# A change to a kernel

A Trainium2 kernel in Tile. Each change is traced through the code before it is run; then its result is given, and at the end why.

## The inputs

From the reference program:

~~~python
D_MODEL = 1024
BATCH = 1
SEQ = 512
DEPTH = 2
MEM_LEN = 256
HEAD_DIM = 64
N_CONV_GROUPS = 6
CONV_CH = N_CONV_GROUPS * HEAD_DIM
CONV_WIDTH = 31
N_Q_HEADS = 6
N_KV_HEADS = 2
SWA_Q = N_Q_HEADS * HEAD_DIM
SWA_KV = N_KV_HEADS * HEAD_DIM
WINDOW = 128
BLOCK = 128
N_MEM_HEADS = 4
MEM_W = N_MEM_HEADS * HEAD_DIM
D_MIX = CONV_CH + SWA_Q + MEM_W
D_IN = 2 * CONV_CH + SWA_Q + 2 * SWA_KV + MEM_W
D_FF = 2816
ROPE_THETA = 10000.0
EPS = 1e-6
kernel_name = "hymba_style_conformer_swa_memory_macaron"
_drawn_inputs = setup_inputs
def setup_inputs(seed: int = 0) -> dict:
    key = jax.random.key(seed)
    ks = iter(jax.random.split(key, 32))
    f32 = jnp.float32
    def w(shape, fan_in):
        return jax.random.normal(next(ks), shape, f32) * (fan_in ** -0.5)
    def gain(shape):
        return 1.0 + 0.02 * jax.random.normal(next(ks), shape, f32)
    def bias(shape):
        return 0.02 * jax.random.normal(next(ks), shape, f32)
    L = DEPTH
    x = jax.random.normal(next(ks), (BATCH, SEQ, D_MODEL), f32)
    mem = jax.random.normal(next(ks), (BATCH, MEM_LEN, D_MODEL), f32)
    positions = jnp.broadcast_to(jnp.arange(SEQ, dtype=jnp.int32)[None, :], (BATCH, SEQ))
    return {
        "x": x,
        "mem": mem,
        "positions": positions,
        "ffn1_norm": gain((L, D_MODEL)),
        "ffn1_w1": w((L, D_MODEL, D_FF), D_MODEL),
        "ffn1_w3": w((L, D_MODEL, D_FF), D_MODEL),
        "ffn1_w2": w((L, D_FF, D_MODEL), D_FF),
        "mix_norm": gain((L, D_MODEL)),
        "w_in": w((L, D_MODEL, D_IN), D_MODEL),
        "conv_w": w((L, CONV_WIDTH, CONV_CH), CONV_WIDTH),
        "conv_b": bias((L, CONV_CH)),
        "conv_ln_g": gain((L, CONV_CH)),
        "conv_ln_b": bias((L, CONV_CH)),
        "swa_q_norm": gain((L, HEAD_DIM)),
        "swa_k_norm": gain((L, HEAD_DIM)),
        "swa_sinks": jax.random.normal(next(ks), (L, N_Q_HEADS), f32),
        "mem_norm": gain((L, D_MODEL)),
        "w_mem_kv": w((L, D_MODEL, 2 * MEM_W), D_MODEL),
        "mem_q_norm": gain((L, HEAD_DIM)),
        "mem_k_norm": gain((L, HEAD_DIM)),
        "w_out": w((L, D_MIX, D_MODEL), D_MIX),
        "ffn2_norm": gain((L, D_MODEL)),
        "ffn2_w1": w((L, D_MODEL, D_FF), D_MODEL),
        "ffn2_w3": w((L, D_MODEL, D_FF), D_MODEL),
        "ffn2_w2": w((L, D_FF, D_MODEL), D_FF),
        "final_norm": gain((L, D_MODEL)),
    }
def setup_inputs(seed=0):
    import zlib
    import numpy as np
    out = dict(_drawn_inputs(seed))
    spreads = {}
    factors = {'ffn1_norm': 4.298,
     'mix_norm': 4.484,
     'conv_ln_g': 4.572,
     'conv_ln_b': 5.1,
     'swa_q_norm': 8.0,
     'swa_k_norm': 8.0,
     'swa_sinks': 27.8,
     'mem_norm': 8.0,
     'mem_q_norm': 8.0,
     'mem_k_norm': 8.0,
     'ffn2_norm': 5.182,
     'conv_b': 2.765}
    for name, (base, spread) in spreads.items():
        noise = np.random.default_rng([zlib.crc32(name.encode()), seed]).standard_normal(out[name].shape)
        drawn = base * np.exp(spread * noise) if base else spread * noise
        out[name] = __import__('jax').numpy.asarray(drawn.astype(out[name].dtype))
    for name, factor in factors.items():
        out[name] = (out[name] * factor).astype(out[name].dtype)
    return out
~~~

## The kernel

This version passes the check below. Parts that the changes do not touch are left out, as marked.

~~~python
import math
from contextlib import ExitStack, nullcontext
import numpy as np
import concourse.bass as bass
import concourse.tile as tile
from concourse import mybir
from concourse._compat import with_exitstack
F32 = mybir.dt.float32
F32R = mybir.dt.float32r
I32 = mybir.dt.int32
AF = mybir.ActivationFunctionType
ALU = mybir.AluOpType
AX = mybir.AxisListType
ALL = slice(None)
P = 128
D = 1024
S = 512
L = 2
MEM = 256
KD = D // P
NT = S // P
FF = 2816
NF = FF // P
QUARTERS = ((0, 6), (6, 6), (12, 6), (18, 4))
CC = 3
TAPS = 31
PAD = TAPS - 1
CCH = 384
NH = 6
NM = 4
HD = 64
EPS = 1e-6
NEG = -1e30
HEADS = (0, 3, 1, 4, 2, 5)
N_FFN1, N_MIX, N_FFN2, N_FIN, N_MEM = range(5)
UNIT = 1024
NC_SMALL = CC * TAPS + 3 * CC
ROW = 4 * HD + NH
PI2 = 2.0 * math.pi
MAGIC = 12582912.0
EARLY = 48
ORDER = "c00 c01 q0 c10 q1 c11 Q0 q2 q3 Q1 c20 c21 Q2 v0 Q3 v1 V0 V1 g0 v2 V2 g1 v3 V3 a t0 t1 t2 s"
def cut(v, bits):
    m, e = math.frexp(v)
    return math.ldexp(math.floor(m * 2**bits), e - bits)
def parts(v):
    a = cut(v, 12)
    b = cut(v - a, 12)
    return a, b, float(np.float32(v - a - b))
@with_exitstack
def trunk(ctx: ExitStack, tc: tile.TileContext, xT, memT, pos, w1a, w3a, w2a, w1b, w3b, w2b,
          wconv, wqk, wvm, wmem, wout, gains, small, rows, consts, out):
    nc = tc.nc
    V, G, A, T = nc.vector, nc.gpsimd, nc.scalar, nc.tensor
    const = ctx.enter_context(tc.tile_pool(name="const", bufs=1))
    res = ctx.enter_context(tc.tile_pool(name="res", bufs=1))
    wst = ctx.enter_context(tc.tile_pool(name="wst", bufs=4))
    gp = ctx.enter_context(tc.tile_pool(name="gp", bufs=4))
    tmp = ctx.enter_context(tc.tile_pool(name="tmp", bufs=4))
    sml = ctx.enter_context(tc.tile_pool(name="sml", bufs=4))
    ps_mm = ctx.enter_context(tc.tile_pool(name="ps_mm", bufs=3, space=bass.MemoryType.PSUM))
    ps_ax = ctx.enter_context(tc.tile_pool(name="ps_ax", bufs=2, space=bass.MemoryType.PSUM))
    turn, tail = [0], [None]
    def queued():
        return tc.issue_after(tail[0].ins)
    def mm():
        turn[0] += 1
        return bank([P, S], "mm" if turn[0] % 4 else "cf")
    def bank(shape, tag):
        if tag == "mm":
            return ps_mm.tile(shape, F32, tag=tag, name=tag)
        return ps_ax.tile(shape, F32, tag=tag, name=tag, bufs=1 if tag == "cf" else 2)
    def tm(name, tag="t", bufs=None):
        return tmp.tile([P, S], F32, tag=tag, name=name, **({"bufs": bufs} if bufs else {}))
    def sm(n, name, tag="s", bufs=9):
        return sml.tile([P, 8], F32, tag=tag, name=name, bufs=bufs)[:, 0:n]
    def raw_tile(src, cols):
        raw = wst.tile([P, UNIT], F32, tag="raw", name="raw", bufs=3)
        nc.sync.dma_start(raw[:, 0:cols], src)
        return raw
    h = res.tile([P, KD, S], F32, name="h")
    gn = const.tile([P, L, 5, KD], F32, name="gn")
    nc.sync.dma_start(gn, gains)
    first = []
    for w in (w1a, w3a):
        first.append(wst.tile([P, UNIT], F32, tag="raw", name="raw", bufs=3))
# ... lines 87 to 94 left out
    cst = const.tile([P, P + 256 + 32], F32, name="cst")
# ... lines 96 to 99 left out
    par = const.tile([P, L, NC_SMALL], F32, name="par")
    nc.sync.dma_start(par, small)
    rw = const.tile([P, L, ROW], F32, name="rw")
    nc.sync.dma_start(rw, rows)
    posi = const.tile([P, NT], I32, name="posi")
    nc.sync.dma_start(posi, pos)
    onesq = const.tile([P, P], F32, name="onesq")
    V.memset(onesq, 1.0)
    nhalf = const.tile([P, 8], F32, name="nhalf")
    V.memset(nhalf, -0.5)
    ypad = const.tile([P, CC, PAD + S], F32, name="ypad")
# ... lines 111 to 113 left out
    nsink = const.tile([P, L, NH], F32, name="nsink")
    V.tensor_scalar(out=nsink, in0=rw[:, :, 4 * HD : 4 * HD + NH], scalar1=-1.0, scalar2=None, op0=ALU.mult)
    def split(hi, lo, x, on):
        A.activation(hi, x, AF.Copy)
        on.tensor_tensor(out=lo, in0=x, in1=hi.bitcast(F32), op=ALU.subtract)
    def split_by_dma(hi, lo, x, src):
        A.activation(hi, x, AF.Copy)
        A.activation(lo, x, AF.Copy, scale=-1.0)
        G.dma_start(lo, src, accum_op=ALU.add)
    def split_scaled(hi, lo, x, col):
        A.activation(hi, x, AF.Copy, scale=col)
        V.scalar_tensor_tensor(out=lo, in0=x, scalar=col, in1=hi.bitcast(F32), op0=ALU.mult, op1=ALU.subtract)
    def pair():
        return (wst.tile([P, UNIT], F32R, tag="whi", name="whi"), wst.tile([P, UNIT], F32R, tag="wlo", name="wlo"))
    def weights(src, cols, on, own=None):
        hi, lo = own or pair()
        if first:
            raw = first.pop(0)
            for c in halves:
                split(hi[:, c], lo[:, c], raw[:, c], V)
            return hi, lo
        raw = raw_tile(src, cols)
        if on is G:
            split_by_dma(hi[:, 0:cols], lo[:, 0:cols], raw[:, 0:cols], src)
        else:
            split(hi[:, 0:cols], lo[:, 0:cols], raw[:, 0:cols], on)
        return hi, lo
    def mm3(ps, a, b, first, last, **more):
        T.matmul(ps, a[0], b[0], start=first, stop=False, **more)
        T.matmul(ps, a[0], b[1], start=False, stop=False, **more)
        tail[0] = T.matmul(ps, a[1], b[0], start=False, stop=last, **more)
    def at(p, *idx):
        return tuple(x[idx] for x in p)
    def blk(k, n=P):
        return slice(k * n, (k + 1) * n)
    def project(ps, w, x):
        for k in range(KD):
            mm3(ps, at(w, ALL, blk(k)), at(x, ALL, k, ALL), k == 0, k == KD - 1)
    def rsq(v, n):
        r = sm(n, f"rsq{n}")
        G.tensor_tensor(out=r, in0=v, in1=nhalf[:, 0:n], op=ALU.pow)
        return r
    def col_sums(st, tag="cf"):
        ss = bank([P, 4], tag)
        for i, x in enumerate(st.sums):
            for t in range(st.n // P):
                tail[0] = T.matmul(ss[:, t : t + 1], x[:, blk(t)], onec, start=i == t == 0, stop=i == len(st.sums) - 1, skip_group_check=True)
        return ss
    def rms_cols(st, width, tag="cf"):
        ss, n = col_sums(st, tag), st.n // P
        v = sm(n, f"ms{n}")
        V.tensor_scalar(out=v, in0=ss[:, 0:n], scalar1=1.0 / width, scalar2=EPS, op0=ALU.mult, op1=ALU.add)
        return rsq(v, n)
    def spread(r):
        pr = bank([P, S], "pt")
        for t in range(NT):
            tail[0] = T.matmul(pr[:, blk(t)], r[:, t : t + 1].to_broadcast([P, P]), ident, start=True, stop=True)
        return pr
    def kept(pr, tag, on=A):
        R = res.tile([P, S], F32, tag=tag, name=tag)
        if on is A:
            A.activation(R, pr, AF.Copy)
        else:
            on.tensor_copy(R, pr)
        return R
    class Stat:
        def __init__(self, tag, n=S, on=None):
            self.sums, self.tag, self.n, self.on = [], tag, n, on
        def square(self, out, src, scale):
            if self.on:
                self.on.tensor_tensor(out=out, in0=src, in1=src, op=ALU.mult)
            else:
                A.activation(out, src, AF.Square, scale=scale)
        def add(self, src, scale=1.0, last=False):
            if not self.sums:
                self.sums.append(res.tile([P, S], F32, tag=self.tag, name=self.tag)[:, 0 : self.n])
                self.square(self.sums[0], src, scale)
                return
            sq = tm("sq", "sq", 2)[:, 0 : self.n]
            self.square(sq, src, scale)
            if last:
                self.sums.append(sq)
            else:
                V.tensor_tensor(out=self.sums[0], in0=self.sums[0], in1=sq, op=ALU.add)
    def operand():
        return (res.tile([P, KD, S], F32R, tag="xhi", name="xhi"), res.tile([P, KD, S], F32R, tag="xlo", name="xlo"))
    class Next:
        def __init__(self, gain, *stats):
            self.x, self.gain, self.stats = operand(), gain, stats
        def __call__(self, d):
            split_scaled(self.x[0][:, d, :], self.x[1][:, d, :], h[:, d, :], self.gain[:, d : d + 1])
            for s, scale in self.stats:
                s.add(h[:, d, :], 1.0 if scale is None else scale[:, d : d + 1])
    QW = 512
    QT = 256
    PLAIN = 4
    def normed(gain, R):
        n = [gp.tile([P, 2, S], F32, tag=("ghi", "glo")[i % 2], name="n") for i in range(KD // 2)]
        for k in range(KD):
            V.scalar_tensor_tensor(out=n[k // 2][:, k % 2], in0=h[:, k, :], scalar=gain[:, k : k + 1], in1=R, op0=ALU.mult, op1=ALU.mult)
        return n
    class Seven:
        def __init__(self, n):
            self.n = n
            self.m = {}
        def quarter(self, half, i, t):
            return self.n[2 * half + i][:, :, blk(t, QT)]
        def first(self):
            near = (res.tile([P, 3, 4, QT], F32R, tag="nsh", name="mh"), res.tile([P, 3, 4, QT], F32R, tag="nsl", name="ml"))
            for i, j in enumerate((1, 2, 6)):
                self.m[j] = at(near, ALL, i)
            self.plain(1, 0, 0)
            self.plain(2, 1, 0)
            f = self.sum((0, 1), (1, 1), ALU.subtract)
            self.sum(f, (0, 0), ALU.subtract, f)
            self.cut(6, f)
        def sum(self, a, b, op, out=None):
            out = tmp.tile([P, UNIT], F32, tag="g", name="msum", bufs=2) if out is None else out
            for i in range(2):
                z = out[:, blk(i, 512)].rearrange("p (k t) -> p k t", k=2)
                V.tensor_tensor(out=z, in0=self.quarter(a[0], i, a[1]) if isinstance(a, tuple) else z, in1=self.quarter(b[0], i, b[1]), op=op)
            return out
        def plain(self, j, half, t):
            for i in range(2):
                hi, lo = at(self.m[j], ALL, blk(i, 2))
                split(hi, lo, self.quarter(half, i, t), V)
        def cut(self, j, f):
            hi, lo = (x.rearrange("p k t -> p (k t)") for x in self.m[j])
            split(hi, lo, f, V)
        def rest(self):
            far = tuple(x.rearrange("p k (u t) -> p (k u) t", t=QT) for x in operand())
            for i, j in enumerate((3, 5, 7, 4)):
                self.m[j] = at(far, ALL, blk(i, 4))
            self.plain(3, 1, 1)
            self.cut(5, self.sum((0, 0), (0, 1), ALU.subtract))
            f = self.sum((1, 1), (0, 1), ALU.subtract)
            self.cut(7, f)
            self.sum(f, (0, 0), ALU.add, f)
            self.sum(f, (1, 0), ALU.subtract, f)
            self.cut(4, f)
    def gated_pair():
        return (gp.tile([P, 2, S], F32R, tag="ghi", name="ghi"), gp.tile([P, 2, S], F32R, tag="glo", name="glo"))
    def gated():
        p = gated_pair()
        return [at(p, ALL, i, ALL) for i in range(2)]
    def unit(x):
        p = pair()
        split(p[0], p[1], x, V)
        return p
    def up_pair(l, w13, f, M):
        raw = [raw_tile(w13[i][l, f], D) for i in range(2)]
        X = []
        for i in range(2):
            x = wst.tile([P, UNIT], F32, tag="aux", name="wsum", bufs=3)
# ... lines 268 to 270 left out
        z = wst.tile([P, UNIT], F32, tag="raw", name="raw", bufs=3)
# ... lines 272 to 275 left out
        x0, x1 = blk(0, QT), blk(1, QT)
        def product(ps, w, half, j, first=False):
            for k in range(4):
                mm3(ps, at(w, ALL, blk(4 * half + k)), at(M.m[j], ALL, k), first and k == 0, k == 3, skip_group_check=True)
        u, g = (tmp.tile([P, 2, S], F32, tag=t, name=t, bufs=n) for t, n in (("u", 1), ("g", 2)))
        part = [tm("part", "sq", 2) for _ in range(2)]
        to = (u, g)
        def add(out, a, b):
            V.tensor_tensor(out=out, in0=a, in1=b, op=ALU.add)
# ... lines 285 to 310 left out
        V.tensor_tensor(out=g, in0=g, in1=u, op=ALU.mult)
# ... lines 312 to 316 left out
    def ffn(l, w13, w2, x, sums, factors, last, at_product, aside=None):
        def up(f, i):
            ps = bank([P, S], "po" if 2 * f + i in (3, 4) else "mm")
            project(ps, weights(w13[i][l, f], 1024, V if f == 0 or f < 3 and l == 0 and w13[0] is w1a else G), x)
            return ps
        def gate(pp, R, u, g, hi, lo):
            V.tensor_tensor(out=u, in0=pp[0], in1=R, op=ALU.mult)
            A.activation(u, u, AF.Silu)
            V.tensor_tensor(out=g, in0=pp[1], in1=R, op=ALU.mult)
            V.tensor_tensor(out=g, in0=g, in1=u, op=ALU.mult)
            split(hi, lo, g, V)
# ... lines 328 to 338 left out
        M = Seven(normed(gain, R))
        with queued():
            for f in range(0, PLAIN, 2):
                u, v = (tmp.tile([P, 2, S], F32, tag=t, name=t, bufs=n) for t, n in (("u", 1), ("g", 2)))
# ... lines 343 to 350 left out
        for q, (f0, nf) in enumerate(QUARTERS):
# ... lines 352 to 355 left out
            begun = []
            def begin(d):
                w = weights(w2[l, d, :, f0 * P : (f0 + nf) * P], nf * P, V)
                ps = bank([P, S], "mm")
                for j in range(nf - 2):
                    mm3(ps, at(w, ALL, blk(j)), g[f0 + j], j == 0, False)
                begun.append((ps, w))
            for d in range(KD):
# ... lines 364 to 370 left out
                if not ahead:
                    last(d)
            if aside and not q:
                aside(added)
    cs = const.tile([P, NT, 32], F32, name="cs")
    sn = const.tile([P, NT, 32], F32, name="sn")
    def rope_tables():
# ... lines 378 to 380 left out
        def rnd(dst, src, mul):
            V.tensor_scalar(out=dst, in0=src, scalar1=mul, scalar2=MAGIC, op0=ALU.mult, op1=ALU.add)
            V.tensor_scalar(out=dst, in0=dst, scalar1=-MAGIC, scalar2=None, op0=ALU.add)
        def mad(dst, x, c, y):
            V.scalar_tensor_tensor(out=dst, in0=x, scalar=c, in1=y, op0=ALU.mult, op1=ALU.add)
        pf = sm(NT, "pf")
        V.tensor_copy(pf, posi)
        V.tensor_tensor(out=ang, in0=invf.unsqueeze(1).to_broadcast(n), in1=pf.unsqueeze(2).to_broadcast(n), op=ALU.mult)
        C = parts(PI2)
# ... lines 390 to 396 left out
        for x, unit in ((a0, 4096.0), (a1, 4096.0 * 1024.0)):
            Q = parts(math.fmod(unit, PI2))
# ... lines 399 to 406 left out
        def fold(dst, shift):
            V.tensor_scalar(out=dst, in0=r, scalar1=shift, scalar2=None, op0=ALU.add)
            rnd(k, dst, 1.0 / PI2)
            for c in C:
                mad(dst, k, -c, dst)
            V.tensor_scalar(out=dst, in0=dst, scalar1=3.1415925, scalar2=-3.1415925, op0=ALU.min, op1=ALU.max)
        fold(q, 0.0)
        fold(z, math.pi / 2)
        A.activation(sn, q, AF.Sin)
        A.activation(cs, z, AF.Sin)
    mT = res.tile([P, 2, MEM], F32, name="mT")
    mvn = res.tile([P, 2, NM, HD + 1], F32, name="mvn")
    G.memset(mvn[:, :, :, HD : HD + 1], 1.0)
    maskr = res.tile([P, P + 256], F32R, name="maskr")
    A.activation(maskr[:, 0:P], cst[:, 0:P], AF.Copy)
    A.activation(maskr[:, P : P + 256], cst[:, P : P + 256], AF.Copy, scale=-1.0)
    identr, maskr = maskr[:, 0:P], maskr[:, P : P + 256]
    rmem = const.tile([P, 2], F32, name="rmem")
    def heads(x):
        return x.rearrange("p (h e) -> p h e", e=HD)
    def head_scale(ps, col, n, out=None):
        sq = tm("hsq", "sq", 2)[:, 0 : n * HD]
        A.activation(sq, ps, AF.Square, scale=col)
        ss, v = sm(n, f"hs{n}"), sm(n, f"hv{n}")
        V.tensor_reduce(out=ss, in_=heads(sq), axis=AX.X, op=ALU.add)
        V.tensor_scalar(out=v, in0=ss, scalar1=1.0 / HD, scalar2=EPS, op0=ALU.mult, op1=ALU.add)
        if out is None:
            return rsq(v, n)
        G.tensor_tensor(out=out, in0=v, in1=nhalf[:, 0:n], op=ALU.pow)
    def per_head(x, r, n):
        V.tensor_tensor(out=heads(x), in0=heads(x), in1=r.unsqueeze(2).to_broadcast([P, n, HD]), op=ALU.mult)
    def row(l, i):
        return rw[:, l, i * HD : (i + 1) * HD]
    cg = res.tile([P, NT, 2, 2, 32], F32, name="cg")
    sg = res.tile([P, NT, 2, 2, 32], F32, name="sg")
    gmem = const.tile([P, HD], F32, name="gmem")
    def tables(l):
        n = [P, NT, 2, 32]
        for i in range(2):
            g = row(l, i).rearrange("p (s e) -> p s e", s=2)
            V.tensor_tensor(out=cg[:, :, i], in0=cs.unsqueeze(2).to_broadcast(n), in1=g.unsqueeze(1).to_broadcast(n), op=ALU.mult)
            for half, sign in ((0, -1.0), (1, 1.0)):
                V.scalar_tensor_tensor(out=sg[:, :, i, half], in0=sn, scalar=sign,
                                       in1=g[:, 1 - half : 2 - half, :].to_broadcast([P, NT, 32]), op0=ALU.mult, op1=ALU.mult)
        V.tensor_tensor(out=gmem, in0=row(l, 2), in1=row(l, 3), op=ALU.mult)
    def to_columns(dst, src, n, tag="pt"):
        pt = bank([P, n, P], tag)
        for c in range(n):
            tail[0] = T.transpose(pt[:, c, :], src[:, blk(c)], ident)
        if dst is not None:
            A.activation(dst, pt[:, 0 : dst.shape[1], :], AF.Copy)
        return pt
    def memory(l):
        st = Stat("st", MEM) if l == 0 else None
        pp = [bank([P, S], "cf"), bank([P, S], "mm")]
        for i in range(2):
            raw = raw_tile(memT[:, 4 * i : 4 * i + 4, :], 1024)
# ... lines 464 to 469 left out
            for n in range(2):
                w = weights(wmem[l, 2 * i + n], 1024, V)
                for t in range(2):
                    for j in range(2):
                        k = 2 * n + j
                        mm3(pp[t], at(m, ALL, slice(k * MEM + t * P, k * MEM + t * P + P)), at(w, ALL, blk(j, 512)),
                            not i and not k, i == 1 and k == 3)
        if st:
            V.tensor_copy(rmem, rms_cols(st, D, "mm"))
        for t in range(2):
            A.activation(mvn[:, t, :, 0:HD], heads(pp[t][:, 256:512]), AF.Copy, scale=rmem[:, t : t + 1])
            q = ypad[:, 2, PAD:][:, blk(t, 256)]
            A.activation(q, pp[t][:, 0:256], AF.Copy, scale=rmem[:, t : t + 1])
            r = head_scale(pp[t][:, 0:256], rmem[:, t : t + 1], NM)
            per_head(q, r, NM)
            V.tensor_tensor(out=heads(q), in0=heads(q), in1=gmem.unsqueeze(1).to_broadcast([P, NM, HD]), op=ALU.mult)
            A.activation(mT[:, :, blk(t)], to_columns(None, q, 2, "mm"), AF.Copy, scale=HD**-0.5)
    def prepare(l, after):
        with tc.issue_after(after.ins):
            if l == 0:
                rope_tables()
            tables(l)
        memory(l)
    def mixer(l, x, st, last):
        o = CC * TAPS
        conv_w = par[:, l, 0:o].rearrange("p (c j) -> p c j", c=CC)
        conv_b, ln_g, ln_b = (par[:, l, o + i * CC : o + (i + 1) * CC] for i in range(3))
        sink = rw[:, l, 4 * HD : 4 * HD + NH]
        here = res.tile([P, 3 * 1024], F32, tag="nsh", name="here")
        there = res.tile([P, 3 * 1024], F32, tag="nsl", name="there")
        qT = here[:, 0:1536].rearrange("p (c s) -> p c s", c=CC)
        kT = here[:, 1536:2048]
        vn = here[:, 2048 : 2048 + NT * 2 * (HD + 1)].rearrange("p (t i e) -> p t i e", t=NT, i=2)
        qmT = there[:, 0:1024].rearrange("p (i s) -> p i s", i=2)
        cv = there[:, 1024:2560].rearrange("p (c s) -> p c s", c=CC)
        G.memset(vn[:, :, :, HD : HD + 1], 1.0)
        scratch = [wst.tile([P, UNIT], F32, tag="aux", name=f"aux{i}", bufs=3) for i in range(3)]
        uu = tmp.tile([P, 2, S], F32, tag="u", name="uu", bufs=1)
        query = [tmp.tile([P, 2, S], F32, tag="g", name="query", bufs=2) for _ in range(2)]
        rings = {"pr": [uu[:, 0], uu[:, 1], tm("pr", "pr", 1)], "ptb": [scratch[0][:, blk(i, S)] for i in range(2)],
                 "yn": [scratch[1][:, blk(i, CCH)] for i in range(2)], "cv": [scratch[2][:, blk(i, S)] for i in range(2)]}
        def ring(name):
            r = rings[name]
            r.append(r.pop(0))
            return r[-1]
        R, rc = None, const.tile([P, NT], F32, tag="rc", name="rc")
        ww = {}
        def spare():
            return tuple(z.rearrange("p i s -> p (i s)") for z in gated_pair())
        biased, raised = {}, {}
        def conv_half(c, i):
            nonlocal R
            ps = mm()
            with queued():
                project(ps, weights(wconv[l, c, i], 1024, V if c + i < 2 else G), x)
            if c == 0:
                with queued():
                    if i == 0:
                        V.tensor_copy(rc, rms_cols(st, D))
                    else:
                        R = kept(spread(rc), "R", V)
            halves.append((c, i, ps))
            while halves and R is not None:
                gate(*halves.pop(0))
        halves = []
        def gate(c, i, ps):
            u = ypad[:, c, PAD:]
            if not i:
                V.tensor_tensor(out=u, in0=ps, in1=R, op=ALU.mult)
                return
            s = ring("cv")
            V.tensor_tensor(out=s, in0=ps, in1=R, op=ALU.mult)
            A.activation(s, s, AF.Sigmoid)
            V.tensor_tensor(out=u, in0=u, in1=s, op=ALU.mult)
        rq = const.tile([P, NT, 8], F32, tag="rq", name="rq")
        rm = const.tile([P, NT, NM], F32, tag="rm", name="rm")
        def queries(t):
            if not t:
                ww["q"] = [weights(wqk[l, i], 1024, G, spare()) for i in range(4)]
            ps = mm()
            with queued():
                for k in range(KD):
                    mm3(ps, at(x, ALL, k, blk(t)), at(ww["q"][k // 2], ALL, blk(k % 2, 512)), k == 0, k == KD - 1)
            q, q2 = query[t // 2][:, t % 2], uu[:, t % 2]
            A.activation(q, ps, AF.Copy, scale=rc[:, t : t + 1])
            head_scale(ps, rc[:, t : t + 1], 8, rq[:, t, :])
            qv, q2v = (z.rearrange("p (h s e) -> p h s e", s=2, e=32) for z in (q, q2))
            for i, (h0, n) in enumerate(((0, NH), (NH, 2))):
                for half in range(2):
                    G.tensor_tensor(out=q2v[:, h0 : h0 + n, half, :], in0=qv[:, h0 : h0 + n, 1 - half, :],
                                    in1=sg[:, t, i, half].unsqueeze(1).to_broadcast([P, n, 32]), op=ALU.mult)
            for i, (h0, n) in enumerate(((0, NH), (NH, 2))):
                z = heads(q)[:, h0 : h0 + n, :]
                V.tensor_tensor(out=z, in0=z, in1=cg[:, t, i].rearrange("p s e -> p (s e)").unsqueeze(1).to_broadcast([P, n, HD]),
                                op=ALU.mult)
            V.tensor_tensor(out=q, in0=q, in1=q2, op=ALU.add)
            per_head(q[:, CCH:], rq[:, t, NH:], 2)
        def query_columns(t):
            with queued():
                pt = to_columns(qT[:, :, blk(t)], query[t // 2][:, t % 2], 4)
            A.activation(kT[:, blk(t)], pt[:, CC, :], AF.Copy, scale=HD**-0.5)
        def values(t):
            if not t:
                ww["v"] = [weights(wvm[l, i], 768, V if i < 2 else G, spare()) for i in range(4)]
            ps = mm() if t < 2 else bank([P, S], "po")
            with queued():
                for k in range(KD):
                    mm3(ps[:, 0:CCH], at(x, ALL, k, blk(t)), at(ww["v"][k // 2], ALL, blk(k % 2, CCH)), k == 0, k == KD - 1)
            A.activation(vn[:, t, :, 0:HD], heads(ps[:, 256:CCH]), AF.Copy, scale=rc[:, t : t + 1])
            q = scratch[0][:, blk(t, 256)]
            A.activation(q, ps[:, 0:256], AF.Copy, scale=rc[:, t : t + 1])
            head_scale(ps[:, 0:256], rc[:, t : t + 1], NM, rm[:, t, :])
        def value_columns(t):
            with queued():
                to_columns(qmT[:, :, blk(t)], scratch[0][:, blk(t, 256)], 2)
        yy, y = [], []
        nmw, esw = (const.tile([P, NT, 2, CC], F32, tag=t, name=t) for t in ("nmw", "esw"))
        nmr = const.tile([P, NT, 2, 2], F32, tag="nmr", name="nmr")
        by_half = lambda z: z.rearrange("p (c i) -> p i c", i=2)
        sinks, nsinks = by_half(sink), by_half(nsink[:, l, :])
        def scored(kind, pairs):
            n = len(pairs)
            b, c = pairs[0]
            W = P if kind == "w" and not b else 2 * P
            pp = [mm()[:, 0 : n * W].rearrange("p (n k) -> p n k", n=n) for _ in range(2)]
            masked = kind == "w"
            with queued():
                if masked:
                    for ps in pp:
                        T.matmul(ps, identr, maskr[:, 256 - W : 256].unsqueeze(1).to_broadcast([P, n, W]), start=True, stop=False,
                                 skip_group_check=True)
                for z, (b, c) in enumerate(pairs):
                    for i in range(2):
                        e = blk(i, HD)
                        q, k = (qT[e, c, blk(b)], kT[e, (b + 1) * P - W : (b + 1) * P]) if masked else (qmT[e, c, blk(b)], mT[e, c, :])
                        tail[0] = T.matmul(pp[i][:, z, :], q, k, start=not masked, stop=True, skip_group_check=True)
            b, c = pairs[0]
            if not masked:
                for i in range(2):
                    V.tensor_reduce(out=nmr[:, b, i], in_=pp[i], axis=AX.X, op=ALU.max)
                biased[len(biased)] = V.scalar_tensor_tensor(out=nmr[:, b], in0=nmr[:, b], scalar=-1.0, in1=by_half(rm[:, b, :]),
                                                             op0=ALU.mult, op1=ALU.mult)
                return pp, W
            if n == 2 and c == 2:
                at_ = lambda x: x[:, b : b + 2, :, 2]
                each = lambda x, i: x[:, b : b + 2, i, 2]
                per = lambda x: x[:, :, 2].unsqueeze(1).to_broadcast([P, 2, 2])
                rr = rq[:, b : b + 2, 4:NH]
            else:
                at_ = lambda x: x[:, b, :, c : c + n]
                each = lambda x, i: x[:, b, i, c : c + n]
                per = lambda x: x[:, :, c : c + n]
                rr = by_half(rq[:, b, 0:NH])[:, :, c : c + n]
            for i in range(2):
                V.tensor_reduce(out=each(nmw, i), in_=pp[i], axis=AX.X, op=ALU.max)
            V.scalar_tensor_tensor(out=at_(nmw), in0=at_(nmw), scalar=-1.0, in1=rr, op0=ALU.mult, op1=ALU.mult)
            biased[len(biased)] = V.tensor_tensor(out=at_(nmw), in0=at_(nmw), in1=per(nsinks), op=ALU.min)
            G.tensor_tensor(out=at_(esw), in0=at_(nmw), in1=per(sinks), op=ALU.add)
            return pp, W
        def turned(kind, b, c, scores, W):
            pr = ring("pr").rearrange("p (i k) -> p i k", i=2)
            nm, rr = (nmw, rq) if kind == "w" else (nmr, rm)
            for i in range(2):
                n = 2 * c + i
                raised[kind, b] = A.activation(pr[:, i, 0:W], scores[i], AF.Exp, bias=nm[:, b, i, c : c + 1], scale=rr[:, b, n : n + 1])
            nk = W // P
            pt = bank([P, 2, 2, P], "pt")
            with queued():
                for i in range(2):
                    for j in range(nk):
                        tail[0] = T.transpose(pt[:, i, j, :], pr[:, i, blk(j)], ident)
            ptb = ring("ptb").rearrange("p (i j q) -> p i j q", i=2, j=2)
            A.activation(ptb[:, :, 0:nk, :], pt[:, :, 0:nk, :], AF.Copy)
            return ptb, nk
        def weighted(kind, b, c, ptb, nk, po):
            with queued():
                for i in range(2):
                    for j in range(nk):
                        v = vn[:, b - nk + 1 + j, i, :] if kind == "w" else mvn[:, j, 2 * c + i, :]
                        tail[0] = T.matmul(po[:, 2 * c + i, :], ptb[:, i, j, :], v, start=(j == 0), stop=(j == nk - 1))
        def scaled(kind, b, po):
            n = NH if kind == "w" else NM
            rd = sm(n, f"rd{n}", "a", 4)
            if kind == "w":
                e = esw[:, b]
                A.activation(e, e, AF.Exp)
                V.tensor_tensor(out=rd.rearrange("p (c i) -> p i c", i=2), in0=po[:, :, HD].rearrange("p (c i) -> p i c", i=2), in1=e, op=ALU.add)
                V.reciprocal(rd, rd)
            else:
                V.reciprocal(rd, po[:, :, HD])
            z = ring("yn")[:, 0 : n * HD]
            V.tensor_tensor(out=heads(z), in0=po[:, :, 0:HD], in1=rd.unsqueeze(2).to_broadcast([P, n, HD]), op=ALU.mult)
            return z
        def attended(kind, b, z):
            n = CC if kind == "w" else 2
            pt = bank([P, n, P], "pt")
            with queued():
                for c in range(n):
                    tail[0] = T.transpose(pt[:, c, :], z[:, blk(c)], ident)
            c = 0
            while c < n:
                k = CC + c + (0 if kind == "w" else CC)
                m = 2 - k % 2
                hi, lo = at(yy[k // 2], ALL, slice(k % 2, 2), blk(b))
                split(hi, lo, pt[:, c : c + m, :], V)
                c += m
        GROUPS = (("r", (0, 0), (0, 1)), ("r", (1, 0), (1, 1)), ("w", (0, 0), (0, 1), (0, 2)), ("w", (1, 0), (1, 1)), ("w", (2, 0), (2, 1)),
                  ("w", (1, 2), (2, 2)), ("r", (2, 0), (2, 1)), ("w", (3, 0), (3, 1)), ("w", (3, 2)), ("r", (3, 0), (3, 1)))
        begun = {}
        def begin(n):
            begun[n] = scored(GROUPS[n][0], GROUPS[n][1:])
        def attention():
            po, left, late, done = {}, {}, None, []
            for kind, *pairs in GROUPS:
                for b, c in pairs:
                    left[kind, b] = left.get((kind, b), 0) + 1
            def close():
                nonlocal late
                if late is None:
                    return
                kind, b, c, *x = late
                late = None
                if (kind, b) not in po:
                    po[kind, b] = bank([P, NH if kind == "w" else NM, HD + 1], "po")
                weighted(kind, b, c, *x, po[kind, b])
                left[kind, b] -= 1
                if not left[kind, b]:
                    done.append((kind, b, scaled(kind, b, po[kind, b])))
            s = begun[0]
            yy.extend([gated_pair() for _ in range(KD // 2)][::-1])
            y.extend(at(p, ALL, i, ALL) for p in yy for i in range(2))
            for n, (kind, *pairs) in enumerate(GROUPS):
                ready = list(done)
                done.clear()
                nxt_s = None
                if n + 1 < len(GROUPS):
                    if n + 1 not in begun:
                        begin(n + 1)
                    nxt_s = begun[n + 1]
                for z, (b, c) in enumerate(pairs):
                    x = turned(kind, b, c, [ps[:, z, :] for ps in s[0]], s[1])
                    close()
                    late = (kind, b, c, *x)
                s = nxt_s
                for r in ready:
                    attended(*r)
            close()
            for r in done:
                attended(*r)
        def taps(c):
            V.tensor_scalar(out=cv[:, c, :], in0=ypad[:, c, 0:S], scalar1=conv_w[:, c, 0:1], scalar2=conv_b[:, c : c + 1],
                            op0=ALU.mult, op1=ALU.add)
            for j in range(1, TAPS):
                n = c * TAPS + j - EARLY
                with tc.issue_after(biased[min(n // 2, len(GROUPS) - 1)].ins) if n >= 0 else nullcontext():
                    V.scalar_tensor_tensor(out=cv[:, c, :], in0=ypad[:, c, j : j + S], scalar=conv_w[:, c, j : j + 1],
                                           in1=cv[:, c, :], op0=ALU.mult, op1=ALU.add)
        def swish():
            s1 = ring("cv")
            G.tensor_tensor(out=s1, in0=cv[:, 0, :], in1=cv[:, 1, :], op=ALU.add)
            G.tensor_tensor(out=s1, in0=s1, in1=cv[:, 2, :], op=ALU.add)
            pm = bank([P, S], "pt")
            T.matmul(pm, onesq, s1, start=True, stop=True)
            st = Stat("st")
            for c in range(CC):
                V.scalar_tensor_tensor(out=cv[:, c, :], in0=pm, scalar=-1.0 / CCH, in1=cv[:, c, :], op0=ALU.mult, op1=ALU.add)
                st.add(cv[:, c, :], last=c == CC - 1)
            RL = kept(spread(rms_cols(st, CCH)), "RL")
            for c in range(CC):
                s = ring("cv")
                V.tensor_tensor(out=s, in0=cv[:, c, :], in1=RL, op=ALU.mult)
                A.activation(s, s, AF.Silu, scale=ln_g[:, c : c + 1], bias=ln_b[:, c : c + 1])
                split(y[c][0], y[c][1], s, V)
        for step in ORDER.split():
            f = {"c": conv_half, "q": queries, "Q": query_columns, "v": values, "V": value_columns, "g": begin, "a": attention,
                 "t": taps, "s": swish}[step[0]]
            f(*map(int, step[1:]))
        oo = []
        for d in range(KD):
            with tc.issue_after(raised["w", 2].ins):
                w = weights(wout[l, d, :, CCH:], 640, G if d < 4 else V)
            ps = bank([P, S], ("mm", "mm", "mm", "cf", "po", "po", "pt", "pt")[d])
            for n in range(5):
                mm3(ps, at(w, ALL, blk(n)), y[CC + n], n == 0, False)
            oo.append(ps)
        more = res.tile([P, 4, 2 * CCH], F32R, tag="nsh", name="whi")
        ours = [[tmp.tile([P, UNIT], F32R, tag="g", name="whi", bufs=2)[:, 0 : 2 * CCH] for _ in range(2)],
                [wst.tile([P, UNIT], F32R, tag="aux", name="whi", bufs=3)[:, 0 : 2 * CCH] for _ in range(2)],
                [more[:, 0], more[:, 1]], [more[:, 2], more[:, 3]]]
        for i, own in enumerate(ours):
            raw = wst.tile([P, UNIT], F32, tag="raw", name="raw", bufs=3)
            for j in range(2):
                nc.sync.dma_start(raw[:, blk(j, CCH)], wout[l, 2 * i + j, :, 0:CCH])
            A.activation(own[0], raw[:, 0 : 2 * CCH], AF.Copy)
            A.activation(own[1], raw[:, 0 : 2 * CCH], AF.Copy, scale=-1.0)
            for j in range(2):
                G.dma_start(own[1][:, blk(j, CCH)], wout[l, 2 * i + j, :, 0:CCH], accum_op=ALU.add)
        for d in range(KD):
            w = at(ours[d // 2], ALL, blk(d % 2, CCH))
            for n in range(CC):
                mm3(oo[d], at(w, ALL, blk(n)), y[n], False, n == CC - 1)
            V.tensor_tensor(out=h[:, d, :], in0=oo[d], in1=h[:, d, :], op=ALU.add)
            last(d)
    st = Stat("st")
    nxt = Next(gn[:, 0, N_FFN1], (st, None))
    for d in range(KD):
        st.on = G if d % 3 < 2 else None
        nxt(d)
    def stages(st, gain):
        def factors(r):
            return gain, kept(spread(r), "R"), lambda: None
        return lambda: rms_cols(st, D), factors
    for l in range(L):
        x, new = nxt.x, Stat("st")
        nxt = None
        def into(gain, *stats):
            def last(d):
                nonlocal nxt
                if d == 0:
                    nxt = Next(gain, *stats)
                nxt(d)
            return last
# ... lines 792 to 795 left out
        before, st = st, Stat("st")
# ... lines 797 to 799 left out
        if l + 1 < L:
            st2 = Stat("RL")
            gg = const.tile([P, KD], F32, name="gg")
            V.tensor_tensor(out=gg, in0=fin, in1=gn[:, l + 1, N_FFN1, :], op=ALU.mult)
            ffn(l, (w1b, w3b), w2b, nxt.x, sums, factors, into(gg, (st, None), (st2, fin)), 1)
            def sums(st=st, st2=st2):
                rf = rms_cols(st, D)
                ss = col_sums(st2)
                v, r2 = sm(NT, "v2"), sm(NT, "r2")
                V.tensor_tensor(out=v, in0=rf, in1=rf, op=ALU.mult)
                V.tensor_tensor(out=v, in0=ss, in1=v, op=ALU.mult)
                V.tensor_scalar(out=v, in0=v, scalar1=1.0 / D, scalar2=EPS, op0=ALU.mult, op1=ALU.add)
                V.tensor_tensor(out=r2, in0=rsq(v, NT), in1=rf, op=ALU.mult)
                return rf, r2
            def factors(r, gg=gg, fin=fin):
                R = kept(spread(r[1]), "R")
                def after():
                    RF = kept(spread(r[0]), "RL")
                    for d in range(KD):
                        V.scalar_tensor_tensor(out=h[:, d, :], in0=h[:, d, :], scalar=fin[:, d : d + 1], in1=RF, op0=ALU.mult, op1=ALU.mult)
                return gg, R, after
        else:
            def last(d):
                st.add(h[:, d, :], last=d == KD - 1)
            ffn(l, (w1b, w3b), w2b, nxt.x, sums, factors, last, 1)
            pr = spread(rms_cols(st, D))
            for d in range(KD):
                V.scalar_tensor_tensor(out=h[:, d, :], in0=h[:, d, :], scalar=fin[:, d : d + 1], in1=pr, op0=ALU.mult, op1=ALU.mult)
                nc.sync.dma_start(out[:, d, :], h[:, d, :])
def _laid_out(i):
# ... lines 830 to 839 left out
    w = f("w_in")
    o = np.cumsum([0, CCH, CCH, CCH, P, P, 256])
    ua, ug, q, k, v, qm = (w[:, :, o[n] : o[n + 1]] for n in range(6))
    a["wconv"] = np.stack([ua, ug]).reshape(2, L, KD, P, CC, P).transpose(1, 4, 0, 3, 2, 5).reshape(L, CC, 2, P, D)
    q = q.reshape(L, D, NH, HD)[:, :, list(HEADS)].reshape(L, D, CCH)
    def rows2(m):
        n = m.shape[-1]
        return m.reshape(L, 4, 2, P, n).transpose(0, 1, 3, 2, 4).reshape(L, 4, P, 2 * n)
# ... lines 848 to 850 left out
    wo = f("w_out")
    sw = wo[:, CCH : 2 * CCH].reshape(L, NH, HD, D)[:, list(HEADS)].reshape(L, CCH, D)
    wo = np.concatenate([wo[:, :CCH], sw, wo[:, 2 * CCH :]], 1)
    a["wout"] = wo.reshape(L, KD, P, KD, P).transpose(0, 3, 2, 1, 4).reshape(L, KD, P, D)
    g = np.stack([f(n) for n in ("ffn1_norm", "mix_norm", "ffn2_norm", "final_norm", "mem_norm")], 1)
    a["gains"] = g.reshape(L, 5, KD, P).transpose(3, 0, 1, 2)
    c3 = lambda n: f(n).reshape(L, CC, P).transpose(2, 0, 1)
    cw = f("conv_w").reshape(L, TAPS, CC, P).transpose(3, 0, 2, 1).reshape(P, L, CC * TAPS)
    a["small"] = np.concatenate([cw, c3("conv_b"), c3("conv_ln_g"), c3("conv_ln_b")], -1)
    r = np.concatenate([f("swa_q_norm"), f("swa_k_norm"), f("mem_q_norm"), f("mem_k_norm"), f("swa_sinks")[:, list(HEADS)]], -1)
    a["rows"] = np.broadcast_to(r, (P, L, ROW))
    qi, kj = np.arange(P)[:, None] + P, np.arange(2 * P)[None]
    band = (qi - kj >= 0) & (qi - kj < P)
    invf = (10000.0 ** (-np.arange(0, HD, 2) / HD)).astype(np.float32)
    a["consts"] = np.concatenate([np.eye(P), np.where(band, 0.0, -NEG), np.broadcast_to(invf, (P, 32))], 1).astype(np.float32)
    return {n: np.ascontiguousarray(v) for n, v in a.items()}
def kernel(**inputs):
    import concourse.bacc as bacc
    from concourse.bass_utils import run_bass_kernel_spmd
    nc = bacc.Bacc("TRN2", target_bir_lowering=False, num_devices=1)
    laid = _laid_out(inputs)
    args = {n: nc.dram_tensor(f"in_{n}", a.shape, mybir.dt.from_np(a.dtype), kind="ExternalInput").ap() for n, a in laid.items()}
    out = nc.dram_tensor("out_0", (P, KD, S), F32, kind="ExternalOutput").ap()
    with tile.TileContext(nc, schedule_with_timeline_sim=True) as tc:
        trunk(tc, out=out, **args)
    r = run_bass_kernel_spmd(nc, [{f"in_{n}": a for n, a in laid.items()}], core_ids=[0])
    got = r.results[0]["out_0"]
    return np.ascontiguousarray(got.transpose(2, 1, 0)).reshape(1, S, D)
~~~

## The check

Each version is built for the chip and then run in the instruction-level simulator with its race detector on. The run must end, and the outputs must be finite and agree with the reference within bounds. A version can fail by a data race, a semaphore race, a deadlock, NaN or inf, wrong values, a read of memory that it has not written, or a refusal by the build. The simulator fills memory that was never written with NaN and refuses most reads of bytes that still belong to an earlier tile. Tile gives a tile its slot at its first write; tiles of one tag take their slots in the order in which the code first writes them, while other ready work may be reordered; a deadlock over slots is found when the kernel is built.

## Change 1, to the kernel above

~~~diff
--- before.py
+++ after.py
@@ -38,8 +38,9 @@
 ROW = 4 * HD + NH
 PI2 = 2.0 * math.pi
 MAGIC = 12582912.0
-EARLY = 48
-ORDER = "c00 c01 q0 c10 q1 c11 Q0 q2 q3 Q1 c20 c21 Q2 v0 Q3 v1 V0 V1 g0 v2 V2 g1 v3 V3 a t0 t1 t2 s"
+ORDER = "c00 c01 q0 c10 q1 c11 Q0 q2 q3 Q1 c20 c21 Q2 v0 Q3 v1 V0 V1 g0 g1 v2 v3 V2 a t0 t1 t2 s"
+EARLY = 58
+LATER = (4, 4, 3, 3, 3, 3, 3, 3, 3, 3)
 def cut(v, bits):
     m, e = math.frexp(v)
     return math.ldexp(math.floor(m * 2**bits), e - bits)
@@ -564,10 +565,11 @@
                                 op=ALU.mult)
             V.tensor_tensor(out=q, in0=q, in1=q2, op=ALU.add)
             per_head(q[:, CCH:], rq[:, t, NH:], 2)
+        keyed = []
         def query_columns(t):
             with queued():
                 pt = to_columns(qT[:, :, blk(t)], query[t // 2][:, t % 2], 4)
-            A.activation(kT[:, blk(t)], pt[:, CC, :], AF.Copy, scale=HD**-0.5)
+            keyed.append(A.activation(kT[:, blk(t)], pt[:, CC, :], AF.Copy, scale=HD**-0.5))
         def values(t):
             if not t:
                 ww["v"] = [weights(wvm[l, i], 768, V if i < 2 else G, spare()) for i in range(4)]
@@ -631,7 +633,7 @@
             nm, rr = (nmw, rq) if kind == "w" else (nmr, rm)
             for i in range(2):
                 n = 2 * c + i
-                raised[kind, b] = A.activation(pr[:, i, 0:W], scores[i], AF.Exp, bias=nm[:, b, i, c : c + 1], scale=rr[:, b, n : n + 1])
+                raised[kind, b, c] = A.activation(pr[:, i, 0:W], scores[i], AF.Exp, bias=nm[:, b, i, c : c + 1], scale=rr[:, b, n : n + 1])
             nk = W // P
             pt = bank([P, 2, 2, P], "pt")
             with queued():
@@ -674,7 +676,7 @@
                 split(hi, lo, pt[:, c : c + m, :], V)
                 c += m
         GROUPS = (("r", (0, 0), (0, 1)), ("r", (1, 0), (1, 1)), ("w", (0, 0), (0, 1), (0, 2)), ("w", (1, 0), (1, 1)), ("w", (2, 0), (2, 1)),
-                  ("w", (1, 2), (2, 2)), ("r", (2, 0), (2, 1)), ("w", (3, 0), (3, 1)), ("w", (3, 2)), ("r", (3, 0), (3, 1)))
+                  ("r", (2, 0), (2, 1)), ("w", (1, 2), (2, 2)), ("r", (3, 0), (3, 1)), ("w", (3, 0), (3, 1)), ("w", (3, 2)))
         begun = {}
         def begin(n):
             begun[n] = scored(GROUPS[n][0], GROUPS[n][1:])
@@ -695,33 +697,55 @@
                 left[kind, b] -= 1
                 if not left[kind, b]:
                     done.append((kind, b, scaled(kind, b, po[kind, b])))
-            s = begun[0]
+            for d in range(2):
+                with tc.issue_after(keyed[2].ins):
+                    out_weights(d)
             yy.extend([gated_pair() for _ in range(KD // 2)][::-1])
             y.extend(at(p, ALL, i, ALL) for p in yy for i in range(2))
             for n, (kind, *pairs) in enumerate(GROUPS):
                 ready = list(done)
                 done.clear()
-                nxt_s = None
-                if n + 1 < len(GROUPS):
-                    if n + 1 not in begun:
-                        begin(n + 1)
-                    nxt_s = begun[n + 1]
+                final = n + 1 == len(GROUPS)
+                if final:
+                    for r in ready:
+                        attended(*r)
+                    ready = []
+                elif n + 1 not in begun:
+                    begin(n + 1)
+                if n in (3, 5):
+                    with tc.issue_after(raised[GROUPS[n - 1][0], *GROUPS[n - 1][-1]].ins):
+                        out_weights(len(out_w))
                 for z, (b, c) in enumerate(pairs):
-                    x = turned(kind, b, c, [ps[:, z, :] for ps in s[0]], s[1])
+                    x = turned(kind, b, c, [ps[:, z, :] for ps in begun[n][0]], begun[n][1])
                     close()
                     late = (kind, b, c, *x)
-                s = nxt_s
+                    if not n and not z:
+                        value_columns(3)
                 for r in ready:
                     attended(*r)
+            out_rows(0, MEMORY)
             close()
+            out_rows(1, MEMORY)
+            out_rows(2, MEMORY)
             for r in done:
                 attended(*r)
+        OWN, MEMORY = range(CC), range(CC, 5)
+        oo, out_w = [], []
+        def out_weights(d):
+            out_w.append(weights(wout[l, d, :, CCH:], 640, G if d < 4 else V))
+        def out_rows(d, rows):
+            if d == len(oo):
+                oo.append(bank([P, S], ("mm", "mm", "mm", "cf", "po", "po", "pt", "pt")[d]))
+            with queued():
+                for n in rows:
+                    mm3(oo[d], at(out_w[d], ALL, blk(n)), y[CC + n], n == CC, False)
         def taps(c):
             V.tensor_scalar(out=cv[:, c, :], in0=ypad[:, c, 0:S], scalar1=conv_w[:, c, 0:1], scalar2=conv_b[:, c : c + 1],
                             op0=ALU.mult, op1=ALU.add)
             for j in range(1, TAPS):
                 n = c * TAPS + j - EARLY
-                with tc.issue_after(biased[min(n // 2, len(GROUPS) - 1)].ins) if n >= 0 else nullcontext():
+                group = sum(n >= sum(LATER[:g]) for g in range(1, len(LATER)))
+                with tc.issue_after(biased[group].ins) if n >= 0 else nullcontext():
                     V.scalar_tensor_tensor(out=cv[:, c, :], in0=ypad[:, c, j : j + S], scalar=conv_w[:, c, j : j + 1],
                                            in1=cv[:, c, :], op0=ALU.mult, op1=ALU.add)
         def swish():
@@ -744,14 +768,10 @@
             f = {"c": conv_half, "q": queries, "Q": query_columns, "v": values, "V": value_columns, "g": begin, "a": attention,
                  "t": taps, "s": swish}[step[0]]
             f(*map(int, step[1:]))
-        oo = []
         for d in range(KD):
-            with tc.issue_after(raised["w", 2].ins):
-                w = weights(wout[l, d, :, CCH:], 640, G if d < 4 else V)
-            ps = bank([P, S], ("mm", "mm", "mm", "cf", "po", "po", "pt", "pt")[d])
-            for n in range(5):
-                mm3(ps, at(w, ALL, blk(n)), y[CC + n], n == 0, False)
-            oo.append(ps)
+            if d == len(out_w):
+                out_weights(d)
+            out_rows(d, OWN if d < 3 else (*MEMORY, *OWN))
         more = res.tile([P, 4, 2 * CCH], F32R, tag="nsh", name="whi")
         ours = [[tmp.tile([P, UNIT], F32R, tag="g", name="whi", bufs=2)[:, 0 : 2 * CCH] for _ in range(2)],
                 [wst.tile([P, UNIT], F32R, tag="aux", name="whi", bufs=3)[:, 0 : 2 * CCH] for _ in range(2)],
~~~

### Trace

1. The diff, in order.
 - Constants: `ORDER` moves `g1` ahead of `v2 v3`, drops `V3`; `EARLY` becomes 58; `LATER` is new.
 - `query_columns`: ScalarE instructions are kept in `keyed`.
 - `turned`: `raised` is keyed by (kind, b, c).
 - `GROUPS`: `("r", (2, 0), (2, 1))` moves ahead of `("w", (1, 2), (2, 2))`, and the r3 group ahead of the two w3 groups. This touches PSUM tags mm, cf, po, pt.
 - `attention`: `out_weights` for d = 0..3 (tags raw, whi, wlo), `value_columns(3)` inside group 0, early `attended` in the last group, `out_rows(0..2, MEMORY)` on tag mm.
 - `taps`: the group index comes from `LATER`.
 - Tail of `mixer`: the output product is split over `out_rows`.

2. New names. `keyed[2]` is read at the start of `a`; Q0, Q1, Q2, Q3 have all run, so it exists. At n=3 the key is `raised["w", 0, 2]`, written in group 2. At n=5 it is `raised["w", 2, 1]`, written in group 4. `OWN`, `MEMORY`, `oo` and `out_w` are bound before the step loop calls `attention`. The old key `raised["w", 2]` has no remaining reader in the printed lines.

3. Scores tiles with `g1` early. `mm()` gives tag mm except on every fourth turn, which gives cf. Six conv halves, four queries and v0, v1 make 12 turns. Then g0 takes turns 13, 14 (mm, mm) and g1 takes 15, 16 (mm, cf). That fills 3 mm slots and the single cf slot. Do v2 and v3 need one? `ps = mm() if t < 2 else bank([P, S], "po")` sends them to po. `begin(2)` comes at n=1, after group 0 has been turned, so it takes the slots of turns 13 and 14. Each later `begin(n + 1)` follows the turning of group n-1. Per layer there are 12 + 20 = 32 turns, so layer 1 repeats the pattern. This place closes.

4. `value_columns(3)` reads `scratch[0][:, blk(3, 256)]`, columns 768:1024. The ring "ptb" lives in the same tile as two halves of 512 columns. The first `ring("ptb")` returns half 0, columns 0:512, already read by V0 and V1. V3 follows that first `turned`, and the second `turned` takes half 1 afterwards. V2 (512:768) ran before `a`. The write of `qmT` block 3 precedes `begin(7)` at n=6, the first reader. Closed by `if not n and not z: value_columns(3)`.

5. Does `out_rows(0, MEMORY)` read y[6], y[7] before all four r blocks are written? Group 7 is r3; its second pair is closed in group 8 at z=0, which appends (r, 3) to `done`. At n=9 `final` is true and `attended` runs for it before the last `turned`. So in trace order the writers precede the reader.

6. Accumulation. `n == CC` starts on n=3, the first of MEMORY, for every d. The OWN rows follow with start False, and the last product stops the group. Blocks 3 and 4 of the 640-column weight pair with y[6] and y[7], and blocks 0..2 with y[3..5]. oo[0..2] take the three mm slots; `swish` afterwards uses pt and cf only. No clash here.

7. Weights. Four pairs (d = 0..3) fill the four whi/wlo slots. The fifth is asked for at d=4, after `out_rows(0, OWN)` has made the last read of pair 0. No pair is taken between these. Fine.

8. The po tiles are next, since `GROUPS` changed order. `bank` gives po `bufs=2`; one tile is made per (kind, b) at its first `close`, and it is last read in `scaled` when `left[kind, b]` reaches 0. Each pair closes one `turned` later. By hand:
 - n=0 z=1: r(0,0) opens r0. n=1 z=0: r(0,1) finishes r0.
 - n=1 z=1 opens r1; n=2 z=0 finishes it.
 - n=2 z=1 opens w0; n=3 z=0, with (0,2), finishes it.
 - n=3 z=1: w(1,0) opens w1. n=4 z=0: w(1,1). `left["w", 1]` started at 3, so it is now 1 and w1 stays open.
 - n=4 z=1: w(2,0) opens w2. n=5 z=0: w(2,1); `left["w", 2]` is 1, so w2 stays open.
 - n=5 z=1: late is r(2,0). `(kind, b) not in po` holds, so `po["r", 2] = bank(..., "po")` asks for a third live po tile.

9. Can a slot come free? w1 and w2 end only after pairs (1,2) and (2,2), now in group 6. Their `weighted` matmuls close at n=6 z=1 and n=7 z=0, later than r2's. `weighted` and the transposes in `turned` run under `with queued():`, that is `tc.issue_after(tail[0].ins)`, and r2's matmul sets `tail[0]`. The transposes of (1,2) therefore sit behind r2's first matmul on TensorE, and the product of (1,2) sits behind those transposes. r2's first write waits for w1 or w2 to be released. The release waits for `scaled`, which waits for the (1,2) product. That is a cycle.

10. Could two po tiles share a bank? [P,6,65] fp32 is 1560 bytes and [P,4,65] is 1040, each padded to a 2 KiB bank. As the Trainium skill's PSUM page states, there are 8 banks per partition. The tags take 3 mm, 1 cf, 2 po and 2 pt, all 8, so no spare exists. In the old order group 5 was w(1,2),(2,2): w1 closed at n=5 z=1 and w2 at n=6 z=0, before r2 opened at n=6 z=1. At most two were live there. The new order alone brings the third.

11. `taps`: `LATER` sums to 32. The largest n is 2*31+30-58 = 34, and `group` is bounded by 9 since range stops there. `biased` holds 10 entries. It closes.

12. Weighing. The weight, score and output moves hold in trace order. The po tag needs three live tiles in two slots, with the freeing matmuls ordered behind the blocked one, whatever the schedule. The forecast is a deadlock over slots, found when the kernel is built and before any value is computed.

Verdict before the run: it deadlocks (chance of passing: 3 in 100).

### Result

The version deadlocked.

~~~text
DeadlockException: Deadlock detected!
Tile raw_5112 (needed by I-5113, InstDMACopy from kernel.py::80) is waiting for a slot of tag 'raw' (without tag= or offset=, a tile's tag is its name) of pool 'wst' (bufs=3); all of that tag's slots are held by raw_5046, raw_5068, raw_5090.
Tile whi_5044 (needed by I-5048, InstActivation from kernel.py::118) is waiting for a slot of tag 'whi' (without tag= or offset=, a tile's tag is its name) of pool 'wst' (bufs=4); all of that tag's slots are held by whi_4385, whi_4392, whi_4536, whi_4631.
Tile po_4658 (needed by I-4659, InstMatmult from kernel.py::651) is waiting for a slot of tag 'po' (without tag= or offset=, a tile's tag is its name) of pool 'ps_ax' (bufs=2); all of that tag's slots are held by po_4566, po_4605.
If the tiles on a line above must be live at the same time, raise bufs= for their tag or give some of them another tag.
  line 894, in kernel: with tile.TileContext(nc, schedule_with_timeline_sim=True) as tc:
~~~

## Trying a fix

Steps 8 and 9 found this fault: po_4658 at line 651 is r2's tile, and po_4566 and po_4605 are w1 and w2. The raw and whi waits follow from it. A repair must finish w1 and w2 before r2 opens, with r3 still ahead of w3.

~~~diff
--- before.py
+++ after.py
@@ -677,5 +677,5 @@
                 c += m
         GROUPS = (("r", (0, 0), (0, 1)), ("r", (1, 0), (1, 1)), ("w", (0, 0), (0, 1), (0, 2)), ("w", (1, 0), (1, 1)), ("w", (2, 0), (2, 1)),
-                  ("r", (2, 0), (2, 1)), ("w", (1, 2), (2, 2)), ("r", (3, 0), (3, 1)), ("w", (3, 0), (3, 1)), ("w", (3, 2)))
+                  ("w", (1, 2), (2, 2)), ("r", (2, 0), (2, 1)), ("r", (3, 0), (3, 1)), ("w", (3, 0), (3, 1)), ("w", (3, 2)))
         begun = {}
         def begin(n):
~~~

w1 now closes at n=5 z=1 and w2 at n=6 z=0, before r2 opens at n=6 z=1. r2 ends at n=7 z=0, r3 at n=8 z=0, and w3 opens after it, so two po slots suffice. The yn ring's two halves are each read by attended before reuse. r3 is still group 7, so qmT is ready and y[6], y[7] are complete before out_rows. The main risk is a hidden fault in the early output products. Chance of passing: 88 in 100.

The patched version passed the check.

The run confirms that two 'po' slots suffice for the patched order; the patched version was not run on a chip. The patch cures the fault and gives up r2 ahead of `("w", (1, 2), (2, 2))`. The cause's "must finish w1 and w2 before r2 opens" is too strong: one of them ending frees the slot r2 needs. Moving pair (1, 2) alone ahead of r2 is another place to mend, untested.

## Why change 1 failed

The check section gives the rule: tiles of one tag are first written in code order, and a tile takes its slot at that write. A po tile is held until its block's last pair has passed `close()` and `scaled`. When both slots hold unfinished blocks, no later block may open before one of them ends. The original kernel kept this by placing the pairs with c=2 of blocks 1 and 2 ahead of r2.

On a chip. The build stops while the instructions are being ordered, so no program exists and nothing reaches a chip.

The trace in hindsight. Step 8 decided it by following each po tile from first `close` to `scaled`; step 9 closed the cycle through `tail[0]`, and step 10 explained the old order's safety. Recounted: turns 13 to 16 give mm, mm, mm, cf; 3 + 1 + 2 + 2 = 8 banks; `LATER` sums to 32; the largest n is 34. The patched version keeps the early `g1`, `value_columns(3)` inside group 0, `out_rows` and `LATER`, so its pass supports the closures in steps 3 to 7 and 11 as far as the simulator goes. No second fault showed.

To carry over. When a change reorders work items whose accumulators open at the first item and close at the last, list the open and close trips of every tile of the tag and compare the peak with `bufs`. Then check whether the releasing instructions are ordered behind the blocked one.
